# A change to a kernel

A Trainium2 kernel in Tile. Each change is traced through the code before it is run; then its result is given, and at the end why.

## The inputs

From the reference program:

~~~python
D_MODEL = 1024
BATCH = 1
SEQ = 512
DEPTH = 1
GRID_W = 64
CTX_LEN = 256
N_HEADS = 8
HEAD_DIM = 128
D_GDN = N_HEADS * HEAD_DIM
CONV_K = 5
GDN_CHUNK = 64
SGU_GROUPS = 8
SGU_GROUP_DIM = 128
D_SGU = SGU_GROUPS * SGU_GROUP_DIM
SGU_CHUNK = 128
ROWS_PER_CHUNK = SGU_CHUNK // GRID_W
N_EXPERT_GROUPS = 4
EXPERTS_PER_GROUP = 8
N_EXPERTS = N_EXPERT_GROUPS * EXPERTS_PER_GROUP
TOP_K = 2
D_EXPERT = 256
N_MOD = 6
EPS = 1e-6
COL_BETA = 3 * D_GDN
COL_A = COL_BETA + 2 * N_HEADS
COL_Z = COL_A + 2 * N_HEADS
COL_U = COL_Z + D_GDN
COL_V = COL_U + D_SGU
COL_GATE = COL_V + D_SGU
D_IN = COL_GATE + 2 * D_MODEL
kernel_name = 'hybrid_gdn_sgu_hmoe_dit_block'
~~~

The reference program's inputs, by name, type and shape:

~~~text
x: float32 [1, 512, 1024]
c: float32 [1, 1024]
ctx: float32 [1, 256, 1024]
c_ctx: float32 [1024]
ada_w: float32 [1, 1024, 6144]
ada_b: float32 [1, 6144]
norm_mix_g: float32 [1, 1024]
w_in: float32 [1, 1024, 8224]
conv_w: float32 [1, 5, 3072]
a_log: float32 [1, 2, 8]
dt_bias: float32 [1, 2, 8]
gdn_norm_g: float32 [1, 128]
sgu_ln_g: float32 [1, 1024]
sgu_ln_b: float32 [1, 1024]
sgu_w: float32 [1, 8, 128, 128]
sgu_b: float32 [1, 8, 128]
w_branch_a: float32 [1, 1024, 1024]
w_branch_b: float32 [1, 1024, 1024]
w_out: float32 [1, 1024, 1024]
norm_ffn_g: float32 [1, 1024]
router_group_w: float32 [1, 1024, 4]
router_group_b: float32 [1, 4]
router_expert_w: float32 [1, 1024, 32]
router_expert_b: float32 [1, 32]
expert_w1: float32 [1, 32, 1024, 256]
expert_w3: float32 [1, 32, 1024, 256]
expert_w2: float32 [1, 32, 256, 1024]
final_norm_g: float32 [1024]
~~~

## The kernel

This version passes the check below. Parts that the changes do not touch are left out, as marked.

~~~python
from contextlib import ExitStack
import numpy as np
import concourse.bass as bass
import concourse.tile as tile
from concourse import bass_utils, mybir
from concourse import bacc as _bacc
from concourse._compat import with_exitstack
F32 = mybir.dt.float32
F32R = mybir.dt.float32r
I32 = mybir.dt.int32
U32 = mybir.dt.uint32
AF = mybir.ActivationFunctionType
ALU = mybir.AluOpType
PSUM = bass.MemoryType.PSUM
DRAM = bass.MemoryType.DRAM
MUL, ADD, SUB = ALU.mult, ALU.add, ALU.subtract
D = 1024
KT = 8
T = 512
TC = 256
H = 8
NP = 4
NCC, NLC = 2, 4
# ... lines 24 to 30 stand in the diff
YROWS = BASE + 64 * NL
EPS = 1e-6
TZ, TU, TV, TG = 24, 32, 40, 48
def bc(ap, axis, n):
    shape = list(ap.shape)
    idx = [slice(None)] * len(shape)
    idx.insert(axis, None)
    shape.insert(axis, n)
    return ap[tuple(idx)].to_broadcast(shape)
class K:
    def __init__(self, ctx, tc, I, O):
        self.ctx, self.tc, self.nc, self.I, self.O = ctx, tc, tc.nc, I, O
        self.q = 0
        self.chain, self.cpos, self.pace_of = [], 0, 4
    def pool(self, name, bufs=1, space=None, es=None):
        kw = {} if space is None else {"space": space}
        return (es or self.ctx).enter_context(self.tc.tile_pool(name=name, bufs=bufs, **kw))
    def mm3(self, ps, wh, wl, xh, xl, kts=KT, first=True, last=True):
        mm = lambda *a, **k: self.pace(self.nc.tensor.matmul(*a, **k))
        for kt in range(kts):
            mm(ps, wh(kt), xh(kt), start=first and kt == 0, stop=False)
            mm(ps, wh(kt), xl(kt), start=False, stop=False)
            mm(ps, wl(kt), xh(kt), start=False, stop=last and kt == kts - 1)
    ER, ER2, EY, HB = 8, 8, 3, 2
    PIECES, XL = ((0, 32), (32, 48), (48, 64), (64, 96), (96, 128)), (3,)
    PACE, LAG, LEAD = (4, 4, 4, 4), 2, (180, 120, 60, 60)
    def after(self, op, first):
        self.tc.add_manual_dep(op.ins, first.ins.name, mybir.DependencyInfo(mybir.DependencyClass.NoSync, mybir.DependencyReason.DATA),
                               reason="order")
    def pace(self, mm):
        g = int(self.cpos // self.pace_of) - self.LAG
        self.cpos += 1
        if 0 <= g < len(self.chain):
            self.tc.add_manual_dep(mm.ins, self.chain[g].name,
                                   mybir.DependencyInfo(mybir.DependencyClass.NoSync, mybir.DependencyReason.DATA),
                                   reason="scan first")
        return mm
# ... lines 68 to 91 left out
    def split(self, hi, lo, src, lo_eng=None):
        nc = self.nc
        a = nc.scalar.copy(hi, src)
        b = (lo_eng or nc.vector).tensor_tensor(lo, src, hi.bitcast(F32), op=SUB)
# ... lines 96 to 103 left out
    def ada_end(self, r, ps, pool):
        nc = self.nc
        sb = pool.tile([128, 512], F32, tag="stage", bufs=2, name="ada_sb")
        self.ada_op = nc.scalar.copy(sb, ps)
# ... lines 108 to 150 left out
        es = ExitStack()
# ... lines 152 to 187 left out
    def wtile(self, src, n=128):
# ... lines 189 to 191 left out
        nc.sync.dma_start(raw, src)
        self.q += 1
        ops = self.split(wh, wl, raw, nc.gpsimd if self.q % 3 == 0 else nc.vector)
        if self.q <= 2:
            for op, first in zip(ops, self.first[self.q - 1]):
                self.after(op, first)
# ... lines 198 to 204 left out
    def gates(self):
        nc, c = self.nc, self.c
        es = ExitStack()
# ... lines 208 to 214 left out
        nc.scalar.copy(raw[:, :TC], pc[0:48])
        nc.scalar.copy(raw[:, TC:], px[0:48])
# ... lines 217 to 222 left out
        nc.vector.tensor_tensor(by_n(a), cols(0), bc(self.dtb, 1, NCH), op=ADD)
# ... lines 224 to 250 left out
        nc.vector.tensor_tensor(g, sp, bc(na, 2, NCH), op=MUL)
# ... lines 252 to 275 left out
        for i, t in enumerate((Gf, flat(eG))):
# ... lines 277 to 280 left out
            nc.scalar.copy(rs, pr)
            nc.sync.dma_start(self.rowsd[i].rearrange("k m t -> m k t"), rs)
        es.close()
    def rows(self, i, k, q, m0):
        return bc(self.rowsd[i, k, NM * q + m0:NM * q + NM].rearrange("m t -> (m t)"), 0, 128)
# ... lines 286 to 296 left out
    def pair_front(self, q):
# ... lines 298 to 305 left out
        for d in range(2):
            nc.gpsimd.tensor_tensor(gr[:, d], gr[:, d], bc(self.G[:, d, q], 2, 128), op=SUB)
        E = gr[:, 1]
        nc.vector.tensor_tensor(E, gr[:, 0], gr[:, 1], op=ALU.min)
        nc.scalar.activation(E, E, AF.Exp)
        for kind, base in (("k", 8), ("v", 16), ("q", 0)):
            t = by_head({"k": kT, "q": qT, "v": vt}[kind])
            for h in range(2):
                ct = base + 2 * q + h
                w = self.wtile(self.I["win"][ct])
# ... lines 316 to 326 left out
            if kind == "k":
                X, n1, cf = self.k_side(P, q, kT, gr, E)
            if kind == "v":
                for g in range(0, NM, 4):
# ... lines 331 to 333 left out
                    nc.vector.tensor_tensor(vt[:, g:g + 4], pt, bc(n1[:, g:g + 4], 2, 128), op=MUL)
        Tm = self.inverse(q, gr[:, 0], X)
# ... lines 336 to 358 left out
        nc.gpsimd.tensor_tensor(S[:, 1], S[:, 0], bc(self.mdn, 1, NML), op=MUL)
        nc.gpsimd.tensor_tensor(S[:, 0], S[:, 0], bc(self.mup, 1, NML), op=MUL)
        return dict(q=q, kT=kT, qd=qd, ktok=ktok, vtok=vt, T=Tm, S=S, cq=cq, cf=cf, st=[None, None])
    def k_side(self, P, q, kT, gr, E):
# ... lines 363 to 376 left out
        nc.vector.tensor_tensor(cf[:, 0], bq, bc(ss, 1, 2), op=MUL)
        nc.gpsimd.tensor_tensor(cf[:, 1], self.bdec[:, :, q], bc(ss, 1, 2), op=MUL)
# ... lines 379 to 391 left out
    def subst(self, L):
# ... lines 393 to 395 left out
        X = self.xp.tile([112, 32, 32], F32, tag="X", name="X")
        XT = self.xp.tile([112, 32, 32], F32, tag="XT", name="XT")
        nc.gpsimd.memset(X[32:64], 0.0)
        for d in range(2):
            for sub in range(2):
                for b in range(2):
                    p0 = 24 * sub + 12 * b
                    r0 = 64 * b + 32 * sub
                    dst = X[64 + p0:64 + p0 + 12] if d else XT[p0:p0 + 12]
                    nc.sync.dma_start(dst, ld[r0:r0 + 32, :, r0:r0 + 32].rearrange("r n c -> n r c"))
        nc.scalar.copy(X[0:48], XT[0:48].rearrange("p r c -> p c r"))
        nc.gpsimd.affine_select(out=X, in_=X, compare_op=ALU.is_gt, fill=0.0, base=0,
                                pattern=[[1, 32], [-1, 32]], channel_multiplier=0)
        for j in range(1, 31):
# ... lines 410 to 412 left out
            nc.vector.tensor_tensor(tv, bc(X[:, j + 1:, j], 2, j), bc(X[:, j, :j], 1, m), op=MUL)
            nc.vector.tensor_tensor(X[:, j + 1:, :j], X[:, j + 1:, :j], tv, op=ADD)
        nc.gpsimd.memset(X.rearrange("p r c -> p (r c)")[:, 0:1024:33], 1.0)
        XT = self.xp.tile([112, 32, 32], F32, tag="XT", name="XT2")
        nc.scalar.copy(XT, X.rearrange("p r c -> p c r"))
        td = self.dp.tile([2, 112, 32, 32], F32, tag="Td", bufs=2, name="Td")
        nc.sync.dma_start(td[0], X)
        nc.sync.dma_start(td[1], XT)
        return td
    def inverse(self, q, L, td):
        nc = self.nc
        U = self.Tm[q % 2]
# ... lines 425 to 433 left out
        for b in range(2):
            for d in range(2):
                for sub in range(2):
                    nc.sync.dma_start(U[band(sub, b), d, :, band(sub, b)], blk(1 - d, d, sub, b))
# ... lines 438 to 449 left out
        nc.scalar.copy(Q, pq)
        pu = self.ps.tile([128, NM, 32], F32, tag="ms", bufs=2, name="pun")
        for n in range(NM):
            for b in range(2):
                for d in range(2):
                    i, o = band(1 - d, b), band(d, b)
                    nc.tensor.matmul(pu[o, n, :], Q[i, n, :], U[i, d, n, i], start=True, stop=True,
                                     tile_position=(i.start, o.start))
        put = self.ps.tile([128, NM, 32], F32, tag="ms", bufs=2, name="put")
        for n in range(NM):
            for d in range(2):
                i = band(1 - d, d)
                nc.tensor.matmul(put[i, n, :], U[i, d, n, i], Q[i, n, :], start=True, stop=True,
                                 tile_position=(i.start, i.start))
        for b in range(2):
            for d in range(2):
                o = band(d, b)
                nc.vector.tensor_copy(U[o, d, :, band(1 - d, b)], pu[o])
        for d in range(2):
            i = band(1 - d, d)
            nc.scalar.copy(AT[i, :, c32(d)], put[i])
        Q = self.xp.tile([128, NM, 64], F32, tag="X", name="Q64")
        for n0, nn in ((0, 8), (8, 4)):
# ... lines 473 to 478 left out
            nc.scalar.copy(Q[:, n0:n0 + nn], pq[:, :nn])
        for n0, nn in ((0, 8), (8, 4)):
            pu = self.ps.tile([128, 8, 64], F32, tag="ms", bufs=2, name="puh")
            for j in range(nn):
                for d in range(2):
                    i, o = half(1 - d), half(d)
                    nc.tensor.matmul(pu[o, j, :], Q[i, n0 + j, :], U[i, d, n0 + j, i], start=True, stop=True,
                                     tile_position=(i.start, o.start))
            for d in range(2):
                o = half(d)
                nc.vector.tensor_copy(U[o, d, n0:n0 + nn, half(1 - d)], pu[o, :nn])
        return U
    def scan_step(self, c, step, d):
# ... lines 492 to 496 left out
        lat, last = n >= NCC, step == NCH - 1
# ... lines 498 to 504 left out
        else:
            if not last:
                dec = P.tile([128, 2, 128], F32, tag=f"dec{d}", name="dec")
                nc.gpsimd.tensor_tensor(dec, st, bc(self.gl[:, d, q, ms[0]:ms[1] + 1], 2, 128), op=MUL)
            for h, m in enumerate(ms):
                i = nc.tensor.matmul(pk[:, h], c["kT"][:, m, :], st[:, h, :], start=True, stop=True)
            hops.append(i.ins)
            R = P.tile([128, 2, 128], F32, tag=f"R{d}", name="R")
            for h, m in enumerate(ms):
                nc.vector.scalar_tensor_tensor(R[:, h], pk[:, h], self.neG[:, d, q, m:m + 1], c["vtok"][:, m, :], op0=MUL, op1=ADD)
        for h, m in enumerate(ms):
            i = nc.tensor.matmul(pv[:, h], c["T"][:, d, m, :], R[:, h], start=True, stop=True)
        hops.append(i.ins)
        ns = None
        if not last:
            vd = P.tile([128, 2, 128], F32, tag=f"vd{d}", name="vd")
            for h, m in enumerate(ms):
                nc.scalar.activation(vd[:, h], pv[:, h], AF.Copy, scale=c["cf"][:, 1, d, m:m + 1])
            for h, m in enumerate(ms):
                i = nc.tensor.matmul(pk[:, h], c["ktok"][:, m, :], vd[:, h], start=True, stop=True)
            hops.append(i.ins)
# ... lines 526 to 530 left out
        if lat:
            j = n - NCC
            vn = P.tile([128, 2, 128], F32, tag=f"vn{d}", name="vn")
            for h, m in enumerate(ms):
                nc.scalar.activation(vn[:, h], pv[:, h], AF.Copy, scale=c["cf"][:, 0, d, m:m + 1])
            if d == 0:
                c["po"], c["end"] = self.psc.tile([128, 2, 2, 128], F32, tag="po", name="po"), None
            po = c["po"][:, d]
            for h in range(2):
                m = 2 * j + h
                i = nc.tensor.matmul(po[:, h], c["qd"][:, d, m, :], st[:, h, :], start=True, stop=False)
                if c["end"]:
                    self.after(i, c["end"])
                c["end"] = nc.tensor.matmul(po[:, h], c["S"][:, d, m, :], vn[:, h], start=False, stop=True)
            o = c["o"][:, 2 * j:2 * j + 2, :]
            if step - NCC < NLC // 2:
                nc.scalar.copy(o, po)
# ... lines 548 to 558 left out
    def pair_out(self, c):
# ... lines 560 to 573 left out
        nc.gpsimd.tensor_tensor(o, o, bc(r, 2, 128), op=MUL)
# ... lines 575 to 585 left out
    def fill(self, n=1):
        for _ in range(n):
            if self.fills:
                self.fills.pop(0)()
    def col_tile(self, tile_i, dst, func, scale=1.0):
        nc = self.nc
        w = self.wtile(self.I["win"][tile_i])
# ... lines 593 to 596 left out
        if dst is not None:
            d = nc.sync.dma_start(dst, t)
            for _ in range(2):
                if self.zero:
                    self.after(self.zero.pop(0)(), d)
# ... lines 602 to 608 left out
    def sgu(self, bp, mp):
# ... lines 610 to 616 left out
        nc.scalar.dma_start(t2, bc(I["bs"], 0, 128))
# ... lines 618 to 623 left out
        for j in range(8):
# ... lines 625 to 629 left out
            nc.scalar.copy(v[:, j], pt)
# ... lines 631 to 646 left out
        for g in range(8):
# ... lines 648 to 653 left out
            nc.vector.scalar_tensor_tensor(t.rearrange("p (n q) -> p n q", n=4), pm, lng[:, g:g + 1],
                                           bc(t2[:, g, :], 1, 4), op0=MUL, op1=ADD)
# ... lines 656 to 658 left out
    def load_split(self, srcs, pool):
# ... lines 660 to 662 left out
        for k, src in enumerate(srcs):
            y = pool.tile([128, T], F32, tag="yl", bufs=2, name="yl")
            nc.scalar.dma_start(y, src)
# ... lines 666 to 676 left out
    def col_row(self, name, col, pool, rpool=None):
# ... lines 678 to 681 left out
        nc.scalar.copy(sb, pt)
        d = self.dp.tile([8, 128], F32, name=name + "d")
        nc.sync.dma_start(d, sb)
        row = (rpool or pool).tile([128, D], F32, name=name)
        nc.sync.dma_start(row, bc(d.rearrange("k p -> (k p)"), 0, 128))
        return row
# ... lines 688 to 697 left out
    def tail_rows(self, pool):
# ... lines 699 to 709 left out
        nc.scalar.dma_start(br, bc(I["br"], 0, 128))
        w3 = pool.tile([128, KT, 36], F32, name="w3")
        nc.gpsimd.tensor_tensor(w3, wr, bc(self.mods[1][:, 0, 8:16], 2, 36), op=MUL)
        nc.gpsimd.tensor_tensor(wr, wr, bc(sc, 2, 36), op=MUL)
# ... lines 714 to 718 left out
    def tail_mix(self, RM, R3):
        nc, I, c = self.nc, self.I, self.c
        es = ExitStack()
# ... lines 722 to 725 left out
        self.m5 = self.col_row("m5r", self.mods[2][:, 0, 8:16], op, self.ep)
        lg = self.ep.tile([128, 4, 36], F32, name="lg")
# ... lines 728 to 734 left out
        self.load_parts(self.ER)
        for n in range(4):
            x1 = xs[n] if n < 3 else load(n)
            for h in range(2):
                po = (psq if n % 2 else self.ps).tile([128, 512], F32, tag="wx", bufs=2, name="pwo")
                ts = slice(128 * n, 128 * n + 128)
                cs = slice(512 * h, 512 * h + 512)
                self.mm3(po, lambda kt: mhi[:, kt, ts], lambda kt: mlo[:, kt, ts],
                         lambda kt: wo[kt][0][:, cs], lambda kt: wo[kt][1][:, cs])
                nc.vector.tensor_tensor(po, po, m2[:, cs], op=MUL)
                nc.vector.tensor_tensor(x1[:, cs], x1[:, cs], po, op=ADD)
            nc.scalar.dma_start(self.x1d[128 * n:128 * n + 128], x1)
            xT = op.tile([128, KT, 128], F32, tag="xT", bufs=1, name="xT")
            for g in range(2):
                pt = self.ps.tile([128, 4, 128], F32, tag="ms", bufs=2, name="pht")
                for j in range(4):
                    k = 4 * g + j
                    nc.tensor.transpose(pt[:, j, :], x1[:, 128 * k:128 * k + 128], self.ident)
                if g:
                    nc.vector.tensor_copy(xT[:, 4 * g:4 * g + 4, :], pt)
                else:
                    nc.scalar.copy(xT[:, 4 * g:4 * g + 4, :], pt)
            pl = self.ps.tile([128, 36], F32, tag="ms", bufs=2, name="plg")
            for kt in range(KT):
                nc.tensor.matmul(pl, xT[:, kt, :], wr[:, kt, :], start=kt == 0, stop=kt == KT - 1)
            ss = op.tile([128, 2], F32, tag="ss2", bufs=2, name="ss2")
            sq = psq.tile([128, D], F32, tag="sq", bufs=1, name="sqx")
            nc.scalar.activation(sq, x1, AF.Square, accum_out=ss[:, 0:1])
            self.norm = nc.scalar.activation(ss[:, 1:2], ss[:, 0:1], AF.Sqrt, scale=1.0 / D, bias=self.eps[:, 0:1])
            nc.vector.reciprocal(ss[:, 1:2], ss[:, 1:2])
            nc.vector.scalar_tensor_tensor(lg[:, n, :], pl, ss[:, 1:2], br, op0=MUL, op1=ADD)
            nc.gpsimd.tensor_tensor(x1, x1, m4, op=MUL)
            nc.vector.scalar_tensor_tensor(x1, x1, ss[:, 1:2], m3, op0=MUL, op1=ADD)
            nc.sync.dma_start(h2d[128 * n:128 * n + 128], x1)
        self.h2d = h2d
        es.close()
        RM.close()
        self.xs = self.pool("xs")
        self.eh = self.pool("eh")
        self.er2 = self.pool("er2")
# ... lines 775 to 781 stand in the diff
        self.iot = lambda t, pat, base=0: nc.gpsimd.iota(t, pattern=pat, base=base, channel_multiplier=0,
                                                         allow_small_or_imprecise_dtypes=True)
        self.w8 = ep.tile([128, 8], F32, name="w8")
        self.iot(self.w8, [[-1, 8]], 8)
        self.we = ep.tile([128, 32], F32, name="we")
# ... lines 787 to 794 stand in the diff
        self.iot(self.row, [[1, 128]])
    def first_max(self, p, w, tag, out=None):
        nc, rp = self.nc, self.ep
        n = p.shape[-1]
        mx = rp.tile([128, 4], F32, name=tag + "m")
        nc.vector.tensor_reduce(mx, p, axis=mybir.AxisListType.X, op=ALU.max)
        eq = rp.tile([128, 4, n], F32, name=tag + "e")
        nc.vector.tensor_tensor(eq, p, bc(mx, 2, n), op=ALU.is_equal)
        nc.vector.tensor_tensor(eq, eq, bc(w, 1, 4), op=MUL)
        if out is None:
            out = rp.tile([128, 4], F32, name=tag + "i")
        nc.vector.tensor_reduce(out, eq, axis=mybir.AxisListType.X, op=ALU.max)
        return mx, out, eq
    def route(self, lg):
        nc, c = self.nc, self.c
        es = ExitStack()
        with self.tc.using_default_side("right"):
            rp = self.rp = self.pool("rp", es=es)
        self.psm = self.pool("psm2", space=PSUM)
        X = mybir.AxisListType.X
        BF = mybir.dt.bfloat16
        iot, w8, we, thr, row = self.iot, self.w8, self.we, self.thr, self.row
        ap = self.ep
        gl, le = lg[:, :, 0:4], lg[:, :, 4:36].rearrange("p n (g e) -> p n g e", g=4)
        gm, gi, geq = self.first_max(gl, w8[:, 4:8], "g")
        nc.vector.tensor_tensor(geq, geq, bc(gi, 2, 4), op=ALU.is_equal)
        t4 = ap.tile([128, 4, 4, 8], F32, name="t4")
        nc.vector.tensor_tensor(t4, le, bc(geq, 3, 8), op=MUL)
        li = ap.tile([128, 4, 8], F32, name="li")
        nc.vector.tensor_reduce(li, t4.rearrange("p n g e -> p n e g"), axis=X, op=ADD)
        ei = ap.tile([128, 2, 4], F32, name="ei")
        l1, i1, eq = self.first_max(li, w8, "a", ei[:, 0])
        nc.vector.tensor_tensor(eq, eq, bc(i1, 2, 8), op=ALU.is_equal)
        nc.vector.scalar_tensor_tensor(li, eq, -3.0e38, li, op0=MUL, op1=ADD)
        l2, _, _ = self.first_max(li, w8, "b", ei[:, 1])
        nc.vector.scalar_tensor_tensor(ei, bc(gi, 1, 2), 8.0, ei, op0=MUL, op1=ADD)
        e8 = ei.rearrange("p k n -> p (k n)")
        OH = ap.tile([128, 8, 32], BF, name="OH")
        nc.vector.tensor_tensor(OH, bc(we, 1, 8), bc(e8, 2, 32), op=ALU.is_equal)
        LT = ap.tile([128, 8, 32], BF, name="LT")
        nc.vector.tensor_tensor(LT, bc(e8, 2, 32), bc(we, 1, 8), op=ALU.is_gt)
        pr = self.ps.tile([128, 4, 32], F32, tag="ms", bufs=2, name="prk")
        for n in range(4):
            ops = [(self.onesb if j < n else self.lt, OH[:, 4 * k + j]) for k in range(2) for j in range(n + 1)]
            ops += [(self.onesb, LT[:, i]) for i in range(8)]
            for i, (a, b) in enumerate(ops):
                nc.tensor.matmul(pr[:, n, :], a, b, start=i == 0, stop=i == len(ops) - 1)
        slot = rp.tile([128, 2, 4, 32], F32, name="slot")
        nc.vector.tensor_tensor(slot, OH.rearrange("p (k n) e -> p k n e", k=2), bc(pr, 1, 2), op=MUL)
        pos = rp.tile([128, 2, 4], F32, name="pos")
        nc.vector.tensor_reduce(pos, slot, axis=X, op=ADD)
        pc = self.ps.tile([128, 2, 32], F32, tag="ms", bufs=2, name="pct")
        for k, t in ((0, LT), (1, OH)):
            for i in range(8):
                nc.tensor.matmul(pc[:, k], self.onesb, t[:, i], start=i == 0, stop=i == 7)
        nc.scalar.copy(self.off, pc[:, 0])
        nc.scalar.copy(self.count, pc[:, 1])
        p8 = pos.rearrange("p k n -> p (k n)")
        ge = rp.tile([128, 8, 9], F32, name="ge")
        nc.vector.tensor_tensor(ge, bc(p8, 2, 9), bc(thr, 1, 8), op=ALU.is_ge)
        r8 = rp.tile([128, 8], F32, name="r8")
        nc.vector.tensor_reduce(r8, ge[:, :, 1:8], axis=X, op=ADD)
        nc.vector.scalar_tensor_tensor(r8, r8, -128.0, p8, op0=MUL, op1=ADD)
        ohr = rp.tile([128, 8, 128], BF, name="ohr")
        for i in range(0, 8, 4):
            nc.vector.tensor_tensor(ohr[:, i:i + 4], bc(row, 1, 4), bc(r8[:, i:i + 4], 2, 128), op=ALU.is_equal)
        ohj = rp.tile([128, 8, 8], F32, name="ohj")
        nc.gpsimd.tensor_tensor(ohj, ge[:, :, 0:8], ge[:, :, 1:9], op=SUB)
        jt = rp.tile([128, 2, 8, 8], BF, name="jt")
        for o in range(2):
            nc.gpsimd.tensor_tensor(jt[:, o], ohj, bc(self.tokn[:, o], 2, 8), op=MUL)
        ptk = self.ps.tile([128, 2, 8], F32, tag="ms", bufs=2, name="ptk")
        for i in range(8):
            nc.tensor.matmul(ptk, ohr[:, i, :], jt[:, :, i, :], start=i == 0, stop=i == 7)
        tkf = rp.tile([128, 8], F32, name="tkf")
        nc.vector.tensor_reduce(tkf, ptk.rearrange("p o j -> p j o"), axis=X, op=ADD)
        tki = self.tki
        self.last = nc.vector.tensor_copy(tki, tkf)
        win = rp.tile([128, 32], F32, name="win")
        self.after(nc.vector.tensor_scalar(win, self.off, 2.0 * T - 64, None, op0=ALU.min), self.last)
        nc.vector.tensor_copy(self.offi, win[0:1])
        eg = rp.tile([128, 4, 4], F32, name="eg")
        self.after(nc.vector.tensor_tensor(eg, gl, bc(gm, 2, 4), op=SUB), self.last)
        nc.scalar.activation(eg, eg, AF.Exp)
        pg = rp.tile([128, 4], F32, name="pg_")
        nc.vector.tensor_reduce(pg, eg, axis=X, op=ADD)
        e2 = rp.tile([128, 4], F32, name="e2")
        self.after(nc.vector.tensor_tensor(e2, l2, l1, op=SUB), self.last)
        nc.scalar.activation(e2, e2, AF.Exp)
# ... lines 884 to 889 stand in the diff
            xg = two[:, j % 2]
            gather = nc.gpsimd.indirect_dma_start(out=xg, out_offset=None, in_=self.h2d,
                                                  in_offset=bass.IndirectOffsetOnAxis(ap=tki[:, j:j + 1], axis=0))
            pt = self.psm.tile([128, 8, 128], F32, tag="p2", bufs=2, name="pxt")
            for k in range(KT):
# ... lines 895 to 917 stand in the diff
        nc.vector.tensor_scalar(ce[:, NS:], rank, float(NB), None, op0=ALU.min)
        nc.vector.tensor_tensor(ce[:, NS:], ce[:, NS:], rank, op=ADD)
        nc.vector.tensor_scalar(de[:, NS:], ce[:, NS:], 64.0, float(CAP * NS), op0=MUL, op1=ADD)
        nc.vector.tensor_scalar(ce, de, float(CAP), None, op0=ADD)
        self.after(nc.gpsimd.tensor_tensor(de, de, win, op=SUB), gather)
        dl = rp.tile([128, 2, 8], F32, name="dl")
        for i, t in enumerate((de, ce)):
            nc.gpsimd.tensor_tensor(slot.rearrange("p k n e -> p (k n) e"), OH, bc(t, 1, 8), op=MUL)
            d = nc.vector.tensor_reduce(dl[:, i], slot.rearrange("p k n e -> p (k n) e"), axis=X, op=ADD)
            self.after(d, self.last)
        yrow = rp.tile([128, 8], F32, name="yrow")
        nc.vector.tensor_tensor(yrow, p8, dl[:, 0], op=ADD)
        past = rp.tile([128, 8], F32, name="past")
        nc.vector.tensor_tensor(past, yrow, dl[:, 1], op=ALU.is_ge)
        nc.vector.tensor_scalar(dl[:, 0], dl[:, 0], -1.0, float(YROWS), op0=MUL, op1=ADD)
        nc.vector.tensor_tensor(past, past, dl[:, 0], op=MUL)
        nc.vector.tensor_tensor(yrow, yrow, past, op=ADD)
        nc.vector.tensor_copy(self.posi, yrow)
        es.close()
    def moe_setup(self):
        nc, c = self.nc, self.c
        BF = mybir.dt.bfloat16
        self.onesb = c.tile([128, 128], BF, name="onesb")
        nc.gpsimd.memset(self.onesb, 1.0)
        self.lt = c.tile([128, 128], BF, name="lt")
        nc.gpsimd.affine_select(out=self.lt, in_=self.onesb, compare_op=ALU.is_gt, fill=0.0, base=0,
                                pattern=[[1, 128]], channel_multiplier=-1)
        self.tokn = c.tile([128, 2, 8], F32, name="tokn")
        for o, (pat, m) in enumerate((([[0, 8]], 1), ([[0, 2], [128, 4]], 0))):
            nc.gpsimd.iota(self.tokn[:, o], pattern=pat, base=0, channel_multiplier=m, allow_small_or_imprecise_dtypes=True)
        self.gate = c.tile([128, 2, 4], F32, name="gate")
        self.count = c.tile([128, 32], F32, name="count")
# ... lines 950 to 956 stand in the diff
    def define_rows(self):
        nc = self.nc
        v = self.ysort[:BASE].rearrange("(e s r) d -> s r e d", s=4, r=32)
        u = self.ysort[BASE:YROWS].rearrange("(e s r) d -> s r e d", s=2, r=32)
# ... lines 961 to 968 stand in the diff
            i, self.nraw = self.nraw, self.nraw + 1
            second = self.er2 and (i < self.ER + self.ER2 or i % (self.ER + self.ER2) >= self.ER) and i >= self.ER
        if second:
# ... lines 972 to 989 stand in the diff
            e, k = self.LOADS[self.loaded]
            r = self.eraw_tile("eraw")
            if e < NS:
# ... lines 993 to 1018 stand in the diff
                r = slice(n * i, n * i + n)
                kw = {} if n == 128 else dict(tile_position=(0, n * i))
                nc.tensor.matmul(p13[r], xw[:, kt, r], w[i][kt // 4][:, kt % 4, :], start=kt == 0, stop=kt == KT - 1, **kw)
        hid = ew.tile([128, 256], F32, tag="hid", bufs=1, name="hid")
        nc.scalar.activation(hid, p13[:, 0:256], AF.Silu)
        nc.vector.tensor_tensor(hid, hid, p13[:, 256:512], op=MUL)
        pt = self.ps.tile([128, 2, 128], F32, tag="ms", bufs=2, name="pht2")
        for j in range(2):
# ... lines 1027 to 1040 stand in the diff
                for i in range(len(es)):
                    r = slice(n * i, n * i + n)
                    kw = {} if n == 128 else dict(tile_position=(0, n * i))
                    nc.tensor.matmul(p2[r, h, :], hT[:, kt, r], w2[i][:, kt, 512 * h:512 * h + 512],
                                     start=kt == 0, stop=kt == 1, **kw)
# ... lines 1046 to 1059 stand in the diff
        nc.vector.tensor_reduce(mx, self.count[0:1, :], axis=mybir.AxisListType.X, op=ALU.max)
        v = nc.values_load(mx, min_val=0, max_val=T, skip_runtime_bounds_check_because="an expert has at most T tokens")
        with tc.If(v > 128):
            pidx = ew.tile([128, 1], F32, name="pidx")
            nc.gpsimd.iota(pidx, pattern=[[0, 1]], base=0, channel_multiplier=1, allow_small_or_imprecise_dtypes=True)
            dst = ew.tile([128, 3, 32], I32, name="dst")
            tkd = self.dp.tile([2 * T + 3 * 128 + 128, 1], I32, name="tkd")
            zt = ew.tile([128, 4], I32, name="zt")
            nc.vector.memset(zt, 0)
            nc.sync.dma_start(tkd[2 * T:].rearrange("(j p) o -> p (j o)", p=128), zt)
            nc.sync.dma_start(tkd[:2 * T].rearrange("(j p) o -> p (j o)", p=128), self.tki)
            for w in range(3):
                a = ew.tile([128, 32], F32, tag="ova", name="ova")
                nc.vector.tensor_scalar(a, self.count, pidx, -128.0 * (w + 1), op0=SUB, op1=ADD)
                nc.vector.tensor_scalar(a, a, 0.0, 1048576.0, op0=ALU.is_le, op1=MUL)
                nc.vector.tensor_tensor(a, a, self.off, op=ADD)
                nc.vector.tensor_scalar(a, a, pidx, 128.0 * (w + 1) + YROWS, op0=ADD, op1=ADD)
                nc.vector.tensor_copy(dst[:, w, :], a)
            cnt = ew.tile([1, 32], I32, name="cnt")
            nc.vector.tensor_copy(cnt, self.count[0:1, :])
            with tc.For_i(0, 32, 1) as e:
                v = nc.values_load(cnt[0:1, bass.ds(e, 1)], min_val=0, max_val=T,
                                   skip_runtime_bounds_check_because="an expert has at most T tokens")
                for w in range(3):
                    with tc.If(v > 128 * (w + 1)):
                        self.expert_dyn(e, w, dst, tkd)
    def expert_dyn(self, e, w, dst, tkd):
        nc, ew = self.nc, self.ew
        ET = mybir.EngineType
        o = nc.values_load(self.offi[0:1, bass.ds(e, 1)], engines=(ET.SP,), min_val=0, max_val=2 * T,
                           skip_runtime_bounds_check_because="a count of the 2 T assignments")
        di = ew.tile([128, 1], I32, tag="di", name="di")
        nc.vector.tensor_copy(di, dst[:, w, bass.ds(e, 1)])
        si = ew.tile([128, 1], I32, tag="dsi", name="dsi")
        nc.sync.dma_start(si, tkd[bass.ds(o + 128 * (w + 1), 128), :])
        raw = []
        for k in range(3):
            r = self.eraw_tile("draw")
            nc.sync.dma_start(r, self.I["we"][bass.ds(e, 1), k].rearrange("o p f -> (o p) f"))
            raw.append(r)
        xg = ew.tile([128, D], F32, tag="ey", bufs=self.EY, name="dxg")
        nc.gpsimd.indirect_dma_start(out=xg, out_offset=None, in_=self.h2d,
                                     in_offset=bass.IndirectOffsetOnAxis(ap=si, axis=0))
        buf = self.eraw_tile("dbuf").rearrange("p (k t) -> p k t", t=128)
        xT, hT = buf[:, 0:KT], buf[:, KT:KT + 2]
# ... lines 1105 to 1115 left out
        for k in range(2):
            pt = self.ps.tile([128, 128], F32, tag="ms", bufs=2, name="dpt2")
            nc.tensor.transpose(pt, hid[:, 128 * k:128 * k + 128], self.ident)
            nc.vector.tensor_copy(hT[:, k, :], pt)
        y = ew.tile([128, D], F32, tag="ey", bufs=self.EY, name="dy")
        for h in range(2):
            p2 = self.ps.tile([128, 512], F32, tag="wx", bufs=2, name="dp2")
            for k in range(2):
                nc.tensor.matmul(p2, hT[:, k, :], raw[2][:, 1024 * k + 512 * h:1024 * k + 512 * h + 512],
                                 start=k == 0, stop=k == 1)
            nc.vector.tensor_tensor(y[:, 512 * h:512 * h + 512], p2, self.m5[:, 512 * h:512 * h + 512], op=MUL)
        nc.gpsimd.indirect_dma_start(out=self.ysort, out_offset=bass.IndirectOffsetOnAxis(ap=di, axis=0),
                                     in_=y, in_offset=None, bounds_check=YROWS + 2 * T - 1, oob_is_err=False)
    def combine_load(self):
        nc, I = self.nc, self.I
        row = self.xst.rearrange("p k t -> p (k t)")
        self.xs4 = [row[:, D * n:D * n + D] for n in range(4)]
        self.gr = row[:, 4 * D:5 * D]
        self.res_load([n for n in range(5) if n not in self.XL])
    def res_load(self, ns, first=None):
        for n in ns:
            i = self.nc.sync.dma_start(*((self.xs4[n], self.x1d[128 * n:128 * n + 128]) if n < 4 else (self.gr, bc(self.I["fg"], 0, 128))))
            if first:
                self.after(i, first)
    def combine(self):
        nc, ew = self.nc, self.ew
        gr, xs = self.gr, self.xs4
        for n in range(4):
            y = self.eraw_tile("yk").rearrange("p (k d) -> p k d", k=2)
            for k in range(2):
                g = nc.gpsimd.indirect_dma_start(out=y[:, k, :], out_offset=None, in_=self.ysort,
                                                 in_offset=bass.IndirectOffsetOnAxis(ap=self.posi[:, 4 * k + n:4 * k + n + 1], axis=0))
# ... lines 1148 to 1164 left out
    def run(self):
# ... lines 1166 to 1169 left out
        L0, L1, L2, L3, L5, R1, R3 = (ExitStack() for _ in range(7))
# ... lines 1171 to 1210 left out
        self.fill(100)
        es = ExitStack()
        with right():
            bp = self.pool("bp", es=es)
            mp = self.pool("mp", es=es)
        hi, lo = self.sgu(bp, mp)
        md = self.dp.tile([8, 128, T], F32, name="md")
        for j in range(8):
            t = self.branch(j, 8 + j, self.I["wb"][j], hi, lo, bp)
            nc.scalar.dma_start(md[j], t)
        es.close()
        L2.close()
        L0.close()
        RM = ExitStack()
        with right():
            rr = self.pool("rr", es=R3)
            rm = self.pool("rm", es=RM)
        self.mhi = rm.tile([128, 8, T], F32R, name="mhi")
        self.mlo = rm.tile([128, 8, T], F32R, name="mlo")
        self.tail_rows(rr)
        yp = self.pool("yp", es=L3)
        yhi, ylo = self.load_split([self.yd[k // 2][:, k % 2] for k in range(8)], yp)
        for j in range(8):
            t = self.branch(j, j, self.I["wa"][j], yhi, ylo, yp)
            b = yp.tile([128, T], F32, tag="mb", bufs=2, name="mb")
            nc.scalar.dma_start(b, md[j])
            nc.vector.tensor_tensor(t, t, b, op=ADD)
            self.split(self.mhi[:, j, :], self.mlo[:, j, :], t)
        self.load_wo(rm)
        L3.close()
        L1.close()
        self.ep = self.pool("ep")
        self.x1d = self.dp.tile([T, D], F32, name="x1d")
        self.er = self.pool("er")
        self.eraw, self.parts, self.hids, self.loaded = {}, {}, {}, 0
        self.nraw, self.er2, self.eid = 0, None, {}
# ... lines 1247 to 1261 stand in the diff
def pack(x, c, ctx, c_ctx, ada_w, ada_b, norm_mix_g, w_in, conv_w, a_log, dt_bias, gdn_norm_g,
         sgu_ln_g, sgu_ln_b, sgu_w, sgu_b, w_branch_a, w_branch_b, w_out, norm_ffn_g,
         router_group_w, router_group_b, router_expert_w, router_expert_b,
         expert_w1, expert_w3, expert_w2, final_norm_g):
    A = lambda t: np.ascontiguousarray(np.asarray(t))
    cm = lambda t: A(np.asarray(t).T.reshape(KT, 128, -1).transpose(1, 0, 2))
    col = lambda v: A(np.asarray(v).reshape(-1, 128).T)
    tiles = lambda w: A(np.asarray(w).reshape(KT, 128, -1, 128).transpose(2, 1, 0, 3))
    w = np.asarray(w_in)[0]
    I = {}
    I["xt"] = cm(np.asarray(x)[0])
    I["ct"] = cm(np.asarray(ctx)[0])
    cc = np.zeros((128, KT, 32), np.float32)
    cc[:, :, 0] = col(np.asarray(c)[0])
    cc[:, :, 1] = col(c_ctx)
    I["cc"] = cc
    I["adaw"] = A(np.asarray(ada_w)[0].reshape(KT, 128, 3, 2, 2, 512).transpose(2, 0, 3, 1, 4, 5))
    I["adab"] = col(np.asarray(ada_b)[0])
    I["gmix"] = col(np.asarray(norm_mix_g)[0])
    I["gffn"] = col(np.asarray(norm_ffn_g)[0])
    I["win"] = np.concatenate([tiles(w[:, :3072]), tiles(w[:, 3104:])], 0)
    wba = np.zeros((D, 48), np.float32)
    wba[:, 0:16] = w[:, 3072 + 16:3072 + 32]
    wba[:, 16:32] = w[:, 3072:3072 + 16]
    dup = np.broadcast_to(np.stack([np.asarray(a_log)[0], np.asarray(dt_bias)[0]]).reshape(2, 1, 8, 2), (2, 128, 8, 2))
    I["wba"] = A(wba.reshape(KT, 128, 48).transpose(1, 0, 2))
    I["alog"], I["dtb"] = A(dup[0]), A(dup[1])
    I["convw"] = A(np.asarray(conv_w)[0].reshape(5, 24, 128).transpose(2, 1, 0))
    I["gng"] = col(np.asarray(gdn_norm_g)[0])
    I["wst"] = A(np.asarray(sgu_w)[0].transpose(2, 0, 1))
    I["bs"] = A(np.asarray(sgu_b)[0])
    I["lng"] = col(np.asarray(sgu_ln_g)[0])
    I["lnb"] = col(np.asarray(sgu_ln_b)[0])
    I["wa"] = tiles(np.asarray(w_branch_a)[0])
    I["wb"] = tiles(np.asarray(w_branch_b)[0])
    I["wo"] = A(np.asarray(w_out)[0])
# ... lines 1298 to 1304 left out
    w2 = np.asarray(expert_w2)[0].reshape(32, 2, 128, D).transpose(0, 2, 1, 3).reshape(32, 1, 128, 2048)
    I["we"] = np.concatenate([w13, w2], 1)
# ... lines 1307 to 1319 left out
~~~

## The check

Each version is built for the chip and then run in the instruction-level simulator with its race detector on. The run must end, and the outputs must be finite and agree with the reference within bounds. A version can fail by a data race, a semaphore race, a deadlock, NaN or inf, wrong values, a read of memory that it has not written, or a refusal by the build. The simulator fills memory that was never written with NaN and refuses most reads of bytes that still belong to an earlier tile. Tile gives a tile its slot at its first write; tiles of one tag take their slots in the order in which the code first writes them, while other ready work may be reordered; a deadlock over slots is found when the kernel is built.

## Change 1, to the kernel above

~~~diff
--- before.py
+++ after.py
@@ -24,7 +24,7 @@
 NCH = NCC + NLC
 NM, NML = 2 * NCH, 2 * NLC
 CAP = 128
-NS, NB = 5, 15
+NS, NB, NW = 3, 15, 5
 NR = 32 - NS
 NL = NR - NB
 BASE = CAP * (NS + NB)
@@ -775,7 +775,7 @@
         self.xst = self.xs.tile([128, KT, 2 * T + 64], F32, name="xst")
         R3.close()
         nc.gpsimd.memset(self.xst[:, :, 2 * T:], 0.0)
-        self.load_parts(self.ER + self.ER2 - 4)
+        self.load_parts(3 * NS)
         self.route(lg)
     def route_tiles(self):
         nc, ep = self.nc, self.ep
@@ -787,8 +787,8 @@
         self.iot(self.we, [[-1, 32]], 40)
         self.thr = ep.tile([128, 9], F32, name="thr")
         self.iot(self.thr, [[128, 9]])
-        self.thr27 = ep.tile([128, NR], F32, name="thr27")
-        self.iot(self.thr27, [[1, NR]])
+        self.thrr = ep.tile([128, NR], F32, name="thrr")
+        self.iot(self.thrr, [[1, NR]])
         self.ids = ep.tile([128, NR], F32, name="ids")
         self.iot(self.ids, [[1, NR]], NS)
         self.row = ep.tile([128, 128], F32, name="row")
@@ -884,6 +884,20 @@
         nc.vector.scalar_tensor_tensor(pg, e2, 1.0, pg, op0=ADD, op1=MUL)
         nc.vector.reciprocal(self.gate[:, 0, :], pg)
         nc.vector.tensor_tensor(self.gate[:, 1, :], self.gate[:, 0, :], e2, op=MUL)
+        kk = rp.tile([128, NR], F32, name="kk")
+        self.after(nc.vector.scalar_tensor_tensor(kk, self.count[:, NS:], 32.0, we[:, NS:], op0=MUL, op1=ADD), self.last)
+        rel = rp.tile([128, NR, NR], BF, name="rel")
+        nc.vector.tensor_tensor(rel, bc(kk, 1, NR), bc(kk, 2, NR), op=ALU.is_gt)
+        rank = rp.tile([128, NR], F32, name="rank")
+        nc.vector.tensor_reduce(rank, rel, axis=X, op=ADD)
+        nc.vector.tensor_tensor(rel[0:1], bc(self.thrr[0:1], 2, NR), bc(rank[0:1], 1, NR), op=ALU.is_equal)
+        trr = rp.tile([1, NR, NR], F32, name="trr")
+        def by_rank(i, t):
+            nc.vector.tensor_tensor(trr, rel[0:1], bc(t, 1, NR), op=MUL)
+            by = rp.tile([1, NR], F32, tag="by", name="by")
+            nc.vector.tensor_reduce(by, trr, axis=X, op=ADD)
+            nc.vector.tensor_copy(self.byi[i], by)
+        by_rank(0, self.ids[0:1])
         for j in range(8):
             if j % 2 == 0:
                 two = self.eraw_tile("xg", True).rearrange("p (k d) -> p k d", k=2)
@@ -895,23 +909,12 @@
                 nc.tensor.transpose(pt[:, k, :], xg[:, 128 * k:128 * k + 128], self.ident)
             nc.scalar.copy(self.xst[:, 0:4, 128 * j:128 * j + 128], pt[:, 0:4])
             nc.vector.tensor_copy(self.xst[:, 4:8, 128 * j:128 * j + 128], pt[:, 4:8])
-        kk = rp.tile([128, NR], F32, name="kk")
-        self.after(nc.vector.scalar_tensor_tensor(kk, self.count[:, NS:], 32.0, we[:, NS:], op0=MUL, op1=ADD), self.last)
-        rel = rp.tile([128, NR, NR], BF, name="rel")
-        nc.vector.tensor_tensor(rel, bc(kk, 1, NR), bc(kk, 2, NR), op=ALU.is_gt)
-        rank = rp.tile([128, NR], F32, name="rank")
-        nc.vector.tensor_reduce(rank, rel, axis=X, op=ADD)
         end = rp.tile([1, 32], F32, name="end")
         nc.gpsimd.tensor_tensor(end, self.off[0:1], win[0:1], op=SUB)
         nc.gpsimd.tensor_tensor(end, end, self.count[0:1], op=ADD)
         nc.gpsimd.tensor_copy(self.cnti, end)
-        nc.vector.tensor_tensor(rel[0:1], bc(self.thr27[0:1], 2, NR), bc(rank[0:1], 1, NR), op=ALU.is_equal)
-        t27 = rp.tile([1, NR, NR], F32, name="t27")
-        by = rp.tile([1, 3, NR], F32, name="by")
-        for i, t in enumerate((self.ids[0:1], win[0:1, NS:], end[:, NS:])):
-            nc.vector.tensor_tensor(t27, rel[0:1], bc(t, 1, NR), op=MUL)
-            nc.vector.tensor_reduce(by[:, i], t27, axis=X, op=ADD)
-        nc.vector.tensor_copy(self.byi, by)
+        by_rank(1, win[0:1, NS:])
+        by_rank(2, end[:, NS:])
         de = rp.tile([128, 32], F32, name="de")
         iot(de, [[CAP, 32]])
         ce = rp.tile([128, 32], F32, name="ce")
@@ -950,7 +953,7 @@
         self.off = c.tile([128, 32], F32, name="off")
         self.offi = c.tile([1, 32], I32, name="offi")
         self.cnti = c.tile([1, 32], I32, name="cnti")
-        self.byi = c.tile([1, 3, NR], I32, name="byi")
+        self.byi = [c.tile([1, NR], I32, name=f"byi{i}") for i in range(3)]
         self.posi = c.tile([128, 8], I32, name="posi")
         self.tki = c.tile([128, 8], I32, name="tki")
         self.ysort = self.dp.tile([YROWS + 2 * T, D], F32, name="ysort")
@@ -961,8 +964,8 @@
         w = self.ysort[YROWS:].rearrange("(e r) d -> e r d", r=128)
         src = self.I["wo"][0:128]
         src4 = src.rearrange("(r e) d -> r e d", e=4)
-        return [lambda b=b, e=e: nc.sync.dma_start(v[b, :, e:e + 4], src4) for b in range(1, 4) for e in range(0, NS + NB, 4)] + \
-            [lambda e=e: nc.sync.dma_start(u[1, :, e:e + 4], src4) for e in range(0, NL, 4)] + \
+        return [lambda b=b, e=e: nc.sync.dma_start(v[b, :, e:min(e + 4, NS + NB)], src4[:, :min(4, NS + NB - e)]) for b in range(1, 4) for e in range(0, NS + NB, 4)] + \
+            [lambda e=e: nc.sync.dma_start(u[1, :, e:min(e + 4, NL)], src4[:, :min(4, NL - e)]) for e in range(0, NL, 4)] + \
             [lambda e=e: nc.sync.dma_start(w[e], src) for e in range(2 * T // 128)]
     def eraw_tile(self, name, second=None):
         if second is None:
@@ -972,18 +975,19 @@
             return self.er2.tile([128, 2048], F32, tag="eraw2", bufs=self.ER2, name=name)
         return self.er.tile([128, 2048], F32, tag="eraw", bufs=self.ER, name=name)
     def units(self):
-        big = [((NS + r,), True) for r in range(NB)]
-        small = [((NS + r, NS + r + 1), True) for r in range(NB, NR, 2)]
-        self.U = [((e,), False) for e in range(NS)]
+        big = [(NS + r,) for r in range(NW)]
+        small = [(NS + r, NS + r + 1) for r in range(NW, NR, 2)]
+        self.U = [(e,) for e in range(NS)]
         while big or small:
-            self.U += big[:3] + small[:1]
-            big, small = big[3:], small[1:]
-        ins = lambda u: [(e, k) for e in self.U[u][0] for k in range(2)]
-        outs = lambda u: [(e, 2) for e in self.U[u][0]]
+            self.U += big[:1] + small[:2]
+            big, small = big[1:], small[2:]
+        ins = lambda u: [(e, k) for e in self.U[u] for k in range(2)]
+        outs = lambda u: [(e, 2) for e in self.U[u]]
         self.LOADS = ins(0)
         for u in range(1, len(self.U)):
             self.LOADS += ins(u) + outs(u - 1)
         self.LOADS += outs(len(self.U) - 1)
+        self.LOADS.sort(key=lambda p: p[0] >= NS)
     def load_parts(self, n):
         nc = self.nc
         while self.loaded < min(n, 96):
@@ -993,26 +997,24 @@
                 nc.sync.dma_start(r, self.I["we"][e, k])
             else:
                 if e not in self.eid:
-                    self.eid[e] = nc.values_load(self.byi[0:1, 0, e - NS:e - NS + 1], engines=(mybir.EngineType.SP,),
+                    self.eid[e] = nc.values_load(self.byi[0][0:1, e - NS:e - NS + 1], engines=(mybir.EngineType.SP,),
                                                  min_val=NS, max_val=31, skip_runtime_bounds_check_because="an expert")
                 nc.sync.dma_start(r, self.I["we"][bass.ds(self.eid[e], 1), k].rearrange("o p f -> (o p) f"))
             self.eraw[e, k] = r
             self.loaded += 1
-    def unit_in(self, u):
+    def window(self, es, past=0):
+        nc = self.nc
+        n = 128 // len(es)
+        xw = self.eh.tile([128, KT, 128], F32, tag="exw", bufs=2, name="exw")
+        for i, e in enumerate(es):
+            src = self.offi[0:1, e:e + 1] if e < NS else self.byi[1][0:1, e - NS:e - NS + 1]
+            o = nc.values_load(src, engines=(mybir.EngineType.Activation,), min_val=0, max_val=2 * T - 64,
+                               skip_runtime_bounds_check_because="the windows lie inside the tile")
+            nc.scalar.copy(xw[:, :, n * i:n * i + n], self.xst[:, :, bass.ds(o + past, n)])
+        return xw
+    def unit_in(self, es, w, xw):
         nc, ew = self.nc, self.ew
-        ET = mybir.EngineType
-        es, _ = self.U[u]
         n = 128 // len(es)
-        w = [[self.eraw.pop((e, k)).rearrange("p (k c) -> p k c", k=4) for k in range(2)] for e in es]
-        if u == 0:
-            xw = self.xst[:, :, 0:128]
-        else:
-            xw = self.eh.tile([128, KT, 128], F32, tag="exw", bufs=2, name="exw")
-            for i, e in enumerate(es):
-                src = self.offi[0:1, e:e + 1] if e < NS else self.byi[0:1, 1, e - NS:e - NS + 1]
-                o = nc.values_load(src, engines=(ET.Activation,), min_val=0, max_val=2 * T - 64,
-                                   skip_runtime_bounds_check_because="the windows lie inside the tile")
-                nc.scalar.copy(xw[:, :, n * i:n * i + n], self.xst[:, :, bass.ds(o, n)])
         p13 = self.ps.tile([128, 512], F32, tag="wx", bufs=2, name="p13")
         for kt in range(KT):
             for i in range(len(es)):
@@ -1027,14 +1029,14 @@
             nc.tensor.transpose(pt[:, j, :], hid[:, 128 * j:128 * j + 128], self.ident)
         hT = ew.tile([128, 2, 128], F32, tag="hT", bufs=self.HB, name="hT")
         nc.vector.tensor_copy(hT, pt)
-        self.hids[u] = hT
-    def unit_out(self, u):
+        return hT
+    def rows_of(self, e):
+        return self.nc.values_load(self.cnti[0:1, e:e + 1] if e < NS else self.byi[2][0:1, e - NS:e - NS + 1],
+                                   engines=(mybir.EngineType.SP,), min_val=0, max_val=2 * T,
+                                   skip_runtime_bounds_check_because="an expert has at most T tokens")
+    def unit_out(self, es, w2, hT, past=0):
         nc, ew = self.nc, self.ew
-        ET = mybir.EngineType
-        es, _ = self.U[u]
         n = 128 // len(es)
-        hT = self.hids.pop(u)
-        w2 = [self.eraw.pop((e, 2)).rearrange("p (k c) -> p k c", k=2) for e in es]
         p2 = self.psm.tile([128, 2, 512], F32, tag="p2", bufs=2, name="p2")
         for h in range(2):
             for kt in range(2):
@@ -1046,14 +1048,34 @@
         y = ew.tile([128, D], F32, tag="ey", bufs=self.EY, name="ey")
         nc.vector.tensor_tensor(y, p2.rearrange("p a b -> p (a b)"), self.m5, op=MUL)
         for i, e in enumerate(es):
-            src = self.cnti[0:1, e:e + 1] if e < NS else self.byi[0:1, 2, e - NS:e - NS + 1]
-            m = nc.values_load(src, engines=(ET.SP,), min_val=0, max_val=2 * T,
-                               skip_runtime_bounds_check_because="an expert has at most T tokens")
-            row = CAP * e if n == 128 else BASE + 64 * (e - NS - NB)
+            m = self.rows_of(e)
+            row = CAP * e if e < NS + NB else BASE + 64 * (e - NS - NB)
             for a, b in self.PIECES:
-                if a < n:
+                if past <= a < past + n:
                     kw = dict(cond=m > a) if a else {}
-                    nc.sync.dma_start(self.ysort[row + a:row + b], y[n * i + a:n * i + b], **kw)
+                    nc.sync.dma_start(self.ysort[row + a:row + b], y[n * i + a - past:n * i + b - past], **kw)
+    def second(self, es, w, w2):
+        src = self.byi[2][0:1, es[0] - NS:es[0] - NS + 1]
+        m = self.nc.values_load(src, min_val=0, max_val=2 * T, skip_runtime_bounds_check_because="an expert has at most T tokens")
+        with self.tc.If(m > 64):
+            self.unit_out(es, w2, self.unit_in(es, w, self.window(es, 64)), 64)
+    def experts(self):
+        done, cur = 0, None
+        for u in range(len(self.U) + 1):
+            self.load_parts(done + self.ER + self.ER2)
+            last, cur = cur, None
+            if u < len(self.U):
+                es = self.U[u]
+                w = [[self.eraw.pop((e, k)).rearrange("p (k c) -> p k c", k=4) for k in range(2)] for e in es]
+                cur = es, w, self.unit_in(es, w, self.window(es) if u else self.xst[:, :, 0:128])
+                done += 2 if len(es) == 1 else 0
+            if last:
+                es, w, hT = last
+                w2 = [self.eraw.pop((e, 2)).rearrange("p (k c) -> p k c", k=2) for e in es]
+                self.unit_out(es, w2, hT)
+                done += 1 if len(es) == 1 else 6
+                if len(es) == 2 and es[0] < NS + NB:
+                    self.second(es, w, w2)
     def overflow(self):
         nc, tc, ew = self.nc, self.tc, self.ew
         mx = ew.tile([1, 1], I32, name="mx")
@@ -1247,15 +1269,7 @@
         self.units()
         self.tail_mix(RM, R3)
         self.ew = self.pool("ew")
-        done = 0
-        for u in range(len(self.U) + 1):
-            self.load_parts(done + self.ER + self.ER2 + 3)
-            if u < len(self.U):
-                self.unit_in(u)
-                done += 2 * len(self.U[u][0])
-            if u:
-                self.unit_out(u - 1)
-                done += len(self.U[u - 1][0])
+        self.experts()
         self.combine_load()
         self.overflow()
         self.combine()
~~~

### Trace

1. The diff, hunk by hunk.
 - Constants: NS 5→3, NW=5 new; NR=29, NL=14, BASE=128·18=2304, YROWS=2304+896=3200.
 - `load_parts(3 * NS)`: 9 parts before `route`, was 12.
 - `thr27`→`thrr`, [128,29].
 - `route`: kk/rel/rank and `by_rank(0, ...)` move before the gathers; `by_rank(1)` and `by_rank(2)` after; `byi` becomes three tiles; `by` is a tag in `rp`.
 - `define_rows`: chunks clipped to 18 and 14.
 - `units`: 5 wide units, 12 pairs; LOADS sorted, static parts first.
 - `load_parts`, `window`, `unit_in`, `rows_of`, `unit_out`: arguments instead of state, `past` offset.
 - `second`: a `tc.If(m > 64)` that rereads w and w2.
 - `experts`: new loop and a new `done` count for tags `eraw` and `eraw2`.

2. `define_rows`. v has e=18: starts 0,4,8,12,16, the last 2 wide with `src4[:, :2]`. u has e=14: starts 0,4,8,12, the last 2 wide. Shapes agree. 15+4+8=27 fills against 26 before. The lines that drain `self.zero` are those in `col_tile`. Rows 32 to 127 of wide slots and 32 to 63 of narrow ones are covered.

3. Ranking. `we[:, NS:]` runs 37 down to 9, a span of 28, below the factor 32, so kk is distinct. `rel[i,j] = kk[j] > kk[i]`, so the sum over j is the rank. Row 0 is then overwritten with `thrr[i] == rank[j]`. Rank was reduced before that, and `ce` reads `rank`, not `rel`. `trr` = rel·t with t of [1,29] broadcast to [1,29,29]. The reduce writes F32 and the copy writes I32. Rank values are at most 28, exact. Who writes `byi[0]` before SP loads it? `by_rank(0, ...)`. `byi[1]` and `byi[2]` are written before `experts`. `by` has one slot: each copy reads it before the next call's reduce, and both stand on VectorE in code order with Tile's waits. Closed.

4. Row addresses. Rank r<15: `ce`=2r, so `de`=128r+384=128(r+3), equal to `CAP * e`. Rank r≥15: (15+r)·64+384 = 2304+64(r-15), equal to the `else` arm. Units with e=8..17 use 64-wide pairs but 128-row slots. Their rows 64 to 127 come from `second`.

5. Is `m` of the first expert enough for the pair? end = off-win+count. A shifted window (off>960) gives end ≤ 1024-960 = 64, so end>64 implies an unshifted window and count>64. If the second expert has count>64, so has the first, which ranks higher, hence it is unshifted too. Rank 15 or later above 64 would need 16·65=1040 assignments out of 1024, impossible. Closed.

6. Bounds. In `window`, o ≤ 960; with past 64 and n 64 the end is 1088, the width of `xst`, whose tail is memset. In `unit_out` with past=64: pieces (64,96) and (96,128) map to y rows 64i+0..64i+64. Both have `cond`. The first pass has 0 ≤ a < 64: three pieces. Wide units take all five. Closed.

7. Small tags in `second`. exw has bufs 2; the order is in(u+1), out(u), second(u). hT has 2 slots: hT of u is freed by `unit_out`, u+1 holds one, and the If takes the other. p2 has 2, ey 3. None needs a tile written later.

8. LOADS after the sort. Static 0..8: (0,0),(0,1),(1,0),(1,1),(0,2),(2,0),(2,1),(1,2),(2,2). Only statics are loaded before `route` (8, then 9), so no `eid` before `byi[0]`. Units: U3=(3), U4=(8,9), U5=(10,11), U6=(4), U7=(12,13), U8=(14,15), U9=(5), U10=(16,17), U11=(18,19). Indices: in3 9,10; in4 11-14; out3 15; in5 16-19; out4 20,21; in6 22,23; out5 24,25; in7 26-29; out6 30; in8 31-34; out7 35,36; in9 37,38; out8 39,40; in10 41-44; out9 45; in11 46-49.

9. Slots. `eraw_tile` sends i%16<8 to `eraw` and i%16≥8 to `eraw2` (8 each); the gathers' `xg` tiles pass True and leave `nraw` alone. At the start `eraw2` holds part 8 and four xg tiles. Parts 9-15 follow: 12 tiles over 8 slots, with the xg tiles freed by transposes already in the code. Fine.

10. `done` by hand. u=0 loads 16; u=1: 18; u=2: 21; u=3: 24; u=4: 27 (done 11). u=5: done 12, load 28: live 11-14 and 16-27; eraw 16-23 = 8, eraw2 11-14 and 24-27 = 8. u=6: done 18, load 34: eraw 16-19,22,23,32,33 = 8; eraw2 24-31 = 8. u=7: done 26, load 42: live 26-41, 8 and 8. u=8: done 27, load 43: eraw2 26-29,31,40,41,42 = 8.

11. u=9: done 33, load 49. Released in code so far: units 0-7. Live: 31-34, 37-48, which is 16 in all. By tag: eraw has 32,33,34,37,38,39,48 = 7. eraw2 has 31 and 40-47 = 9, against `bufs=self.ER2` = 8. The total fits but the split does not. Part 47 can take a slot only when one of the other eight is released; in code order part 31, which is (14,0), is among the first.

12. Who reads part 31 last? `unit_in` of U8, already emitted at u=8, and `self.second(es, w, w2)` for U8 at u=9, since 14 < NS+NB. That stands after this iteration's `load_parts`. So the first write of part 47 precedes, in code, the `tc.If` whose body holds the last reads of the tile it waits for. Could ordinary reordering save it? Without an If it could: nothing in second(8) needs part 47. But an If is scheduled as one discrete unit whose inside does not mix with the outside. If the code before the If must be placed before it, part 47 waits on a release behind the branch and the branch waits for part 47's block: a cycle. Whether the scheduler may place the whole If ahead of a pending earlier load is not printed. The old loop read 3 further ahead, with no If among its units.

13. Correction check at other places. u=10: load 57, live 41-56, 8 and 8. u=11: load 58, eraw2 41-44,46,47,56,57 = 8. u=12: done 48, load 64, eraw2 46,47,56-63 = 10; but 46 and 47 belong to (18,19), with no `second`, and `unit_in` of U11 is already in the code. That one closes. Only u=9 crosses an If.

14. Weighing. Ranks, rows, windows and conditions close. The only fault found is the ninth live tile of `eraw2` at u=9, released only inside the following If. It is independent of the data and would be met at build time, as a deadlock over slots. The remaining doubt is whether the If may be hoisted over the waiting load. The forecast is a deadlock found by the build.

Verdict before the run: it deadlocks (chance of passing: 36 in 100).

### Result

The version passed the check. It also gave the right result on a Trainium2 chip.

## Why change 1 passed

A near version read memory that it had not written, or went out of bounds:

~~~text
RuntimeError: Attempt to read data for sbuf tensor byi0_103 (id: 22) accessed memory that's uninitialized
~~~

From that version to this one:

~~~diff
--- before.py
+++ after.py
@@ -988,4 +988,5 @@
             self.LOADS += ins(u) + outs(u - 1)
         self.LOADS += outs(len(self.U) - 1)
+        self.LOADS.sort(key=lambda p: p[0] >= NS)
     def load_parts(self, n):
         nc = self.nc
~~~

The easiest break was an expert id read before it exists. `self.load_parts(3 * NS)` asks for nine parts before `self.route(lg)`, and `by_rank(0, self.ids[0:1])`, the first writer of `self.byi[0]`, stands inside `route`.

Without the sort, the interleaved order is (0,0),(0,1),(1,0),(1,1),(0,2),(2,0),(2,1),(1,2),(3,0), with (2,2) only later. The ninth part belongs to expert slot 3. It takes the `else` arm, where `nc.values_load(self.byi[0][0:1, e - NS:e - NS + 1], ...)` reads a tile nobody has written. That matches the near version's message, which names `byi0_103`.

`self.LOADS.sort(key=lambda p: p[0] >= NS)` is stable. It moves exactly nine parts, three for each of slots 0 to 2, to the front, so (2,2) is ninth and every part before `route` uses a static index. Slot 3's load then follows `by_rank(0, ...)` in code, and Tile orders the read after that write. The deciding rule comes from the code and the message: a register load needs its tile written earlier in program order.

The second risk, slots, also held. At u=9 `eraw2` has nine tiles live in code order over eight slots, yet the build found no cycle.

The trace in hindsight. Step 12 left its deciding question open, and step 14 wrongly turned it into the verdict. The count in step 11 recomputes correctly: parts 31 and 40 to 47 against `bufs=self.ER2`.

The cycle in step 12 holds only if the `tc.If` in `second` cannot be placed while the earlier load of part 47 waits for a slot; the step said that this was not printed, and the forecast took it as likely. "Scheduled as one discrete unit" forbids only mixing inside with outside; it does not fix the unit behind every earlier instruction. The check's rule says other ready work may be reordered. Part 47 is (18,1), first used by U11. Neither `unit_in` of U9, `unit_out` of U8 nor `second` for U8 needs it, so no data cycle was shown. Likely the If was placed first and the load took part 31's slot afterwards; no message shows the placement.

Step 8 did close the real risk ("no `eid` before `byi[0]`"), but step 14 did not rank it as the riskiest access or name the sort line that closes it.

To carry over. When a prefetch list mixes statically indexed parts with parts indexed by computed values, list the parts requested before the computation and check that each is static. A tile count above `bufs` in code order is a slot deadlock only if work needed to release the slot really depends on the waiting tile or on work held behind it, by data or by order (such as the order of first writes in one tag, or an `If` scheduled as one unit).
